# A change to a kernel

A Trainium2 kernel in Tile. Each change is traced through the code before it is run; then its result is given, and at the end why.

## The inputs

From the reference program:

~~~python
D_MODEL = 1024
BATCH = 1
SEQ = 1024
DEPTH = 1
DEC_BATCH = 1
DEC_SEQ = 64
PAST_LEN = 512
CHUNK = 64
N_HEADS_A = 16
N_KV_A = 4
HEAD_DIM_A = 64
GROUP_A = N_HEADS_A // N_KV_A
WINDOW = 128
WINDOW_CHUNKS = WINDOW // CHUNK
BAND = (WINDOW_CHUNKS + 1) * CHUNK
ROT_DIM = HEAD_DIM_A // 4
ROPE_THETA = 500000.0
WIDTH_A = N_HEADS_A * HEAD_DIM_A
KV_WIDTH_A = N_KV_A * HEAD_DIM_A
N_HEADS_B = 8
HEAD_DK_B = 128
HEAD_DV_B = 128
CONV_W = 4
QK_WIDTH_B = N_HEADS_B * HEAD_DK_B
WIDTH_B = N_HEADS_B * HEAD_DV_B
CONV_CH = 2 * QK_WIDTH_B + WIDTH_B
SPLITS = (WIDTH_A, KV_WIDTH_A, KV_WIDTH_A, WIDTH_A, CONV_CH, N_HEADS_B, N_HEADS_B, WIDTH_B, D_MODEL, D_MODEL)
D_IN = sum(SPLITS)
ALPHA = (2.0 * DEPTH) ** 0.25
BETA_INIT = (8.0 * DEPTH) ** -0.25
LN_EPS = 1e-5
RMS_EPS = 1e-6
L2_EPS = 1e-6
NEG_INF = -1e30
kernel_name = "hybrid_swa_sink_gated_deltanet_stream_step"
_first_inputs = setup_inputs
_narrow_inputs = setup_inputs
~~~

The reference program's inputs, by name, type and shape:

~~~text
x_prompt: float32 [1, 1024, 1024]
x_sample: float32 [1, 64, 1024]
cache_attn_k: float32 [1, 128, 4, 64]
cache_attn_v: float32 [1, 128, 4, 64]
state_conv: float32 [1, 3, 3072]
state_delta: float32 [1, 8, 128, 128]
w_in: float32 [1024, 8720]
attn_sinks: float32 [16]
conv_w: float32 [4, 3072]
a_log: float32 [8]
dt_bias: float32 [8]
delta_norm_w: float32 [128]
w_o_attn: float32 [1024, 1024]
w_o_delta: float32 [1024, 1024]
w_out: float32 [1024, 1024]
ln_g: float32 [1024]
ln_b: float32 [1024]
~~~

## The kernel

This version passes the check below. Parts that the changes do not touch are left out, as marked.

~~~python
import itertools
from contextlib import ExitStack, contextmanager, nullcontext
import numpy as np
import concourse.bacc as bacc
import concourse.bass as bass
import concourse.tile as tile
from concourse import mybir
from concourse.bass_utils import run_bass_kernel_spmd
F32 = mybir.dt.float32
F32R = mybir.dt.float32r
I32 = mybir.dt.int32
U8 = mybir.dt.uint8
# ... lines 13 to 17 left out
D = 1024
SEQ = 1024
DEC = 64
NT = SEQ + DEC
KT = 8
PAST = 512
CH = 64
NCH = SEQ // CH + 1
NPAIR = 4
ALPHA = 2.0 ** 0.25
LN_EPS = 1e-5
RMS_EPS = 1e-6
# ... lines 30 to 37 stand in the diff
BLOCKS = (70000, 76000, 52000, 79000)
NORM = 11984
STEP = (2200, 2100, 1450)
PROD = 3672
# ... lines 42 to 48 stand in the diff
        self.nc, self.tc, self.I, self.O = nc, tc, I, O
        self.n = 0
        self.order = EARLY
        self.hp = 0
        self.wn = 0
# ... lines 54 to 57 left out
    def urgent(self):
        tc = self.tc
        p = tc.cur_priority
        tc.cur_priority = self.hp
        yield
        self.hp = tc.cur_priority
        tc.cur_priority = p
    def t(self, pool, shape, tag, dt=F32, bufs=None):
        kw = {} if bufs is None else {"bufs": bufs}
        return pool.tile(shape, dt, tag=tag, name=self.nm(tag), **kw)
    def ps(self, shape=(128, 512)):
        return self.bgp.tile([128, 512], F32, tag="bg", name=self.nm("bg"), bufs=5)
    def pjt(self):
        return self.pjp.tile([128, 512], F32, tag="pj", name=self.nm("pj"), bufs=3)
    def split(self, hi, lo, raw):
        self.nc.scalar.activation(hi, raw, AF.Copy)
        self.nc.vector.tensor_tensor(lo, raw, hi.bitcast(F32), ALU.subtract)
    def rsqrt(self, out, a, tag, w):
# ... lines 76 to 78 left out
        m = out.shape[0]
        ti, tf = ti[:m], tf[:m]
        nc.vector.tensor_scalar(ti, a.bitcast(I32), 1, None, ALU.logical_shift_right)
        nc.vector.tensor_scalar(out.bitcast(I32), ti, -1.0, float(0x5F3759DF), ALU.mult, ALU.add)
        for _ in range(3):
# ... lines 84 to 91 stand in the diff
        tc = self.tc
        need = 0
        base = tc.cur_priority
        lead, rest = base, base + 400_000
        for want in chain:
            lead = tc.cur_priority
            tc.cur_priority = rest
            need += want * scale
            while need > 0:
                n = next(fill, None)
                if n is None:
                    need = 0
                else:
                    need -= n
            rest = tc.cur_priority
            tc.cur_priority = lead
        tc.cur_priority = rest
    @staticmethod
    def drain(work):
        for _ in work:
            pass
    def weights(self, parts=1, also=None):
        nc = self.nc
        with self.urgent():
            raw = self.t(self.wp, [128, KT, 128], "wraw", bufs=2)
            hi = self.t(self.wp, [128, KT, 128], "whi", F32R, bufs=2)
            lo = self.t(self.wp, [128, KT, 128], "wlo", F32R, bufs=2)
            for i in range(parts):
                k = slice(i * KT // parts, (i + 1) * KT // parts)
                nc.sync.dma_start(raw[:, k], self.I["w_tiles"][self.wn][:, k])
# ... lines 122 to 136 left out
    def project(self, evac, edge=False, w=None, soon=False):
        hi, lo = w or self.weights()
        pss = [None] * 3
        if edge:
            for g, (a, n) in enumerate(GROUPS):
                pss[g] = self.ps() if bool(w) == EDGE else self.pjt()
            for i, kt in enumerate(self.order):
                for g, (a, n) in enumerate(GROUPS):
                    yield from self.mm3(pss[g][:, :n], hi, lo, kt, a, n, i == 0, i == KT - 1)
            with self.urgent():
                for g, (a, n) in enumerate(GROUPS):
                    evac(g, a, n, pss[g][:, :n])
        else:
            for g, (a, n) in enumerate(GROUPS):
                ps = self.pjt()
                for kt in range(KT):
                    yield from self.mm3(ps[:, :n], hi, lo, kt, a, n, kt == 0, kt == KT - 1)
                with self.urgent() if soon else nullcontext():
                    evac(g, a, n, ps[:, :n])
    def load_x(self):
        nc = self.nc
        raw = self.t(self.pl, [128, KT, NT], "pl")
        self.ring = [self.t(self.rp, [128, 2, NT], "ring", F32R) for _ in range(KT)]
        self.w0 = []
# ... lines 161 to 167 stand in the diff
            step = 1 if g == 0 else 2
            ks = range(0, KT, step)
            def also(i):
                for k in (2 * i, 2 * i + 1):
                    load(k, step, a, n, nc.sync)
            if g < 2:
                self.w0.append(self.weights(4 if g == 0 else 2, also if g == 0 else None))
            with self.urgent():
                if g > 0:
                    for k in ks:
                        load(k, step, a, n, nc.sync)
                for kt in range(KT):
                    xk = self.ring[kt]
                    self.split(xk[:, 0, a : a + n], xk[:, 1, a : a + n], raw[:, kt, a : a + n])
    def fetch(self, src, raw, order=range(KT)):
        for kt in order:
            self.nc.sync.dma_start(raw[kt], src[kt])
    def refill(self, raw, src, order):
        self.order = order
        self.fetch(src, raw, [k for k in order if k < len(raw)])
        w = self.weights()
        raw = list(raw)
# ... lines 190 to 195 left out
    def reload(self, raw):
        new = []
        for kt in self.order:
            with self.urgent():
                xk = self.t(self.rp, [128, 2, NT], "ring", F32R)
                self.split(xk[:, 0, :], xk[:, 1, :], raw[kt])
            new.append(xk)
        self.ring = [new[self.order.index(kt)] for kt in range(KT)]
    def consts(self):
        nc, I = self.nc, self.I
        cf = self.t(self.cp, [128, 2 * 128 + 2 * 64], "cf")
        nc.sync.dma_start(cf, I["cf"])
        c = lambda i: cf[:, i * 128 : (i + 1) * 128]
        self.ident, self.stru2 = c(0), c(1)
        self.later = self.t(self.cp, [128, 128], "later", F32R)
        nc.scalar.activation(self.later, self.stru2, AF.Copy)
# ... lines 212 to 218 stand in the diff
        nc.sync.dma_start(sm, I["small"])
        self.convw = sm[:, 0:96].rearrange("p (t j) -> p t j", j=4)
        self.sconv = sm[:, 96:168].rearrange("p (t j) -> p t j", j=3)
        self.alog, self.dtb, self.dnw = sm[:, 168:172], sm[:, 172:176], sm[:, 176:177]
        self.sink = sm[:, 177:185].rearrange("p (g u) -> p g u", u=2)
        self.m4, self.m16, self.m32, self.m64 = sm[:, 185:189], sm[:, 189:191], sm[:, 191:195], sm[:, 195:197]
# ... lines 225 to 247 stand in the diff
            ps = self.pjt()
            o = ps[:m, :272]
            for kt in range(KT):
                if t < 8:
                    xh, xl = (self.ring[kt][:, s, t * 128 : t * 128 + m] for s in (0, 1))
                    self.mm(o, xh, hi[:, kt], kt == 0, False)
                    self.mm(o, xl, hi[:, kt], False, False)
                    self.mm(o, xh, lo[:, kt], False, kt == KT - 1)
                else:
                    self.mm(ps[:, :272], rest[:, kt], hi[:, kt], kt == 0, False)
                    self.mm(ps[:, :272], rest[:, kt], lo[:, kt], False, kt == KT - 1)
            nc.scalar.activation(self.V[:m, t, :], ps[:m, :256], AF.Copy)
# ... lines 260 to 268 stand in the diff
        self.mm(sw[:, :144], swap, abt.rearrange("p t c -> p (t c)"))
        sw = sw[:, :144].rearrange("p (t c) -> p t c", c=16)
        gb = self.t(self.rq, [128, 18, 8], "gb")
        g4 = gb.rearrange("p (t two) c -> p t two c", two=2)
        nc.vector.tensor_copy(g4[0:64, :, 0, :], abt[0:64, :, 0:8])
        nc.vector.tensor_copy(g4[64:128, :, 0, :], sw[64:128, :, 8:16])
        nc.vector.tensor_copy(g4[0:64, :, 1, :], sw[0:64, :, 0:8])
        nc.vector.tensor_copy(g4[64:128, :, 1, :], abt[64:128, :, 8:16])
        gbr = gb.rearrange("p c k -> p k c")
        W = [128, 4, NCH]
        tt = lambda s: self.t(self.rq, W, s)
# ... lines 280 to 282 left out
        nc.scalar.activation(ex, aa, AF.Exp, scale=-1.0)
# ... lines 284 to 291 left out
        be = self.t(self.cp, W, "beta")
# ... lines 293 to 298 left out
        ps = self.ps()
        cols = 4 * NCH
        for i, m in enumerate((tri2, self.stru2, onelo, onehi)):
            self.mm(ps[:, i * cols : (i + 1) * cols], m, gf)
        dec = self.t(self.cp, [128, 4, 4, NCH], "dec")
        nc.scalar.activation(dec.rearrange("p a b c -> p (a b c)"), ps[:, : 4 * cols], AF.Exp)
        self.egc, self.kd, egl0, egl1 = (dec[:, i] for i in range(4))
# ... lines 306 to 388 stand in the diff
            dst = (self.gA, self.gB)[i // 8]
            def ev(g, a, n, ps):
                th = self.t(self.mp, [128, 384], "gt", bufs=3)
                nc.scalar.activation(th[:, :n], ps, AF.Tanh, scale=0.5)
                nc.sync.dma_start(dst[i % 8, :, a : a + n], th[:, :n])
            yield from self.project(ev)
# ... lines 395 to 418 stand in the diff
                    nc.vector.tensor_reduce(mx[:, hf, b : b + 1], ps[:, b * 192 + off : b * 192 + off + nk], AX.X, ALU.max)
            else:
                nc.vector.tensor_reduce(mx[:, hf, :nb], ps[:, : 192 * nb].rearrange("p (b k) -> p b k", k=192), AX.X, ALU.max)
        ns = self.nsink[:, 2 * gp : 2 * gp + 2, u, None].to_broadcast([128, 2, nb])
        nc.vector.scalar_tensor_tensor(nm[:, :, :nb], mx[:, :, :nb], -0.125, ns, ALU.mult, ALU.min)
        nc.vector.tensor_tensor(es[:, :, :nb], nm[:, :, :nb], ns, ALU.subtract)
        nc.scalar.activation(es[:, :, :nb], es[:, :, :nb], AF.Exp)
        P = self.t(self.at, [128, 2, 384], "P", bufs=2)
        for hf, ps in enumerate(sc):
            for b, off, k0, nk in spans:
                k = slice(b * 192 + off, b * 192 + off + nk)
# ... lines 430 to 432 left out
        for hf in range(2):
            for b, off, k0, nk in spans:
                k = slice(b * 192 + off, b * 192 + off + nk)
                nc.vector.tensor_scalar(P[:, hf, k], P[:, hf, k], sm[:, hf, b : b + 1], None, ALU.mult)
        return P
    def flip(self, cp, P):
        nc = self.nc
        PT = self.t(self.at, [128, 3, 2, 128], "PT", bufs=2)
        if cp == 0:
            parts = [(1, 128, 64), (2, 256, 128)]
        elif cp == 8:
            parts = [(0, 0, 128), (1, 128, 64)]
        else:
            parts = [(0, 0, 128), (1, 128, 128), (2, 256, 128)]
        for hf in range(2):
            ps = self.pjt() if hf else self.ps()
            for j, c0, w in parts:
                self.tr(ps[:w, j * 128 : (j + 1) * 128], P[:, hf, c0 : c0 + w])
            ev = nc.vector.tensor_copy if hf else nc.scalar.copy
            if 0 < cp < 8:
                ev(PT[:, :, hf, :], ps[:, :384].rearrange("p (j m) -> p j m", m=128))
            else:
                for j, c0, w in parts:
                    ev(PT[:w, j, hf, :], ps[:w, j * 128 : (j + 1) * 128])
        return PT
    def values(self, cp, gp, u, PT, o):
        full, lw, up = slice(0, 128), slice(0, 64), slice(64, 128)
        if cp == 8:
            terms = [[(self.cv, full, 0), (self.V[:, 8], lw, 1)]]
        elif cp == 0:
            terms = [[(self.V[:, 0], lw, 1)], [(self.V[:, 0], full, 2)]]
        else:
            terms = [
                [(self.V[:, cp - 1], full, 0), (self.V[:, cp], lw, 1)],
                [(self.V[:, cp], full, 2), (self.V[:, cp - 1], up, 1)],
            ]
        for b, tl in enumerate(terms):
            for i, (v, p, j) in enumerate(tl):
                for hf in range(2):
                    g = 2 * gp + hf
# ... lines 473 to 496 stand in the diff
            if i < len(units):
                P[units[i]] = self.scores(*units[i])
# ... lines 499 to 504 stand in the diff
                prev = [None]
                def ev(g, a, n, ps, s=s, h=h, ct=ct, prev=prev):
                    pre = self.t(self.bp, [128, 390], "pre", bufs=2)
                    if g == 0:
                        nc.gpsimd.memset(pre[:, 0:3], 0.0)
                    else:
                        nc.gpsimd.tensor_copy(pre[:, 0:3], prev[0][:, 384:387])
                    if g < 2:
                        nc.scalar.activation(pre[:, 3 : 3 + n], ps, AF.Copy)
                        w = n
                    else:
                        nc.scalar.activation(pre[:, 3:259], ps[:, :256], AF.Copy)
                        nc.gpsimd.tensor_copy(pre[:, 259:262], self.sconv[:, ct, :])
                        nc.scalar.activation(pre[:, 262:326], ps[:, 256:320], AF.Copy)
                        w = 323
                        nc.gpsimd.tensor_copy(self.ncv[:, ct, 0, :], pre[:, 256:259])
                        nc.gpsimd.tensor_copy(self.ncv[:, ct, 1, :], pre[:, 323:326])
                    acc = self.t(self.bp, [128, 384], "acc", bufs=2)
                    th = self.t(self.mp, [128, 384], "gt", bufs=3)
                    cw = lambda j: self.convw[:, ct, j : j + 1]
                    nc.scalar.activation(acc[:, :w], pre[:, 0:w], AF.Copy, scale=cw(0))
                    for j in range(1, 4):
                        nc.vector.scalar_tensor_tensor(acc[:, :w], pre[:, j : j + w], cw(j), acc[:, :w], ALU.mult, ALU.add)
                    nc.scalar.activation(th[:, :w], acc[:, :w], AF.Tanh, scale=0.5)
                    for i, m in ((0, n),) if g < 2 else ((0, 256), (259, 64)):
                        c = (a + (i and 256)) // CH
                        o = qkv[:, s, c : c + m // CH, h, :]
# ... lines 532 to 538 stand in the diff
        for h in range(2):
            def ev(g, a, n, ps):
                th = self.t(self.mp, [128, 384], "gt", bufs=3)
                nc.scalar.activation(th[:, :n], ps, AF.Tanh, scale=0.5)
                nc.vector.scalar_tensor_tensor(th[:, :n], th[:, :n], 1.0, ps, ALU.add, ALU.mult)
                nc.sync.dma_start(self.zsd[2 * p + h, :, a : a + n], th[:, :n])
            last = p == NPAIR - 1
            yield from self.project(ev, edge=last and h == 1, soon=last)
    def logs(self, p, grp):
        c0, n = grp
        S = [128, n, 64]
# ... lines 550 to 555 left out
    def decay(self, grp, gm):
        nc = self.nc
        n = grp[1]
        S = [128, n, 64]
        ps = self.ps()
# ... lines 561 to 566 left out
    def products(self, grp, qkv, d, dt):
        nc = self.nc
        c0, n = grp
        cs = slice(c0, c0 + n)
        S = [128, n, 64]
        ps = self.ps()
# ... lines 573 to 582 left out
    def blocks(self, p, d):
        nc = self.nc
        MT = d["MT"]
        W = [128, NCH]
        rk, F, nF, nk = (self.t(self.bp, W, s, bufs=2) for s in ("rk", "F", "nF", "nk"))
# ... lines 588 to 611 left out
        T = tf.rearrange("p (b i j) -> p b i j", b=2, j=16)
# ... lines 613 to 625 left out
    def prep(self, p, grp, qkv, d, e):
        nc = self.nc
        c0, n = grp
        cs = slice(c0, c0 + n)
# ... lines 630 to 635 left out
        def spread(dst, src, m, w):
            S = [128, n, m.shape[1], w]
# ... lines 638 to 650 left out
        B = [128, n, 128]
        spread(X, d["XC"][:, cs], self.m16, 16)
        spread(V, d["UC"][:, cs], self.m16, 16)
        ps = turn(k2)
# ... lines 655 to 664 left out
        ps = turn(v2)
# ... lines 666 to 680 left out
        ps = turn(q2)
# ... lines 682 to 748 left out
    def steps(self, p, qkv, d):
# ... lines 750 to 753 left out
        for gi, (c0, n) in enumerate(CGROUPS):
# ... lines 755 to 763 left out
            self.drain(side)
# ... lines 765 to 770 left out
        rq, ro = (self.t(self.bp, [128, NCH], s, bufs=2) for s in ("rq", "ro"))
# ... lines 772 to 781 left out
        for c0, n in CGROUPS:
# ... lines 783 to 810 left out
            def ev(g, a, n, ps):
                tg = self.t(self.mp, [128, 384], "gt", bufs=3)
                nc.sync.dma_start(tg[:, :n], self.gA[t, :, a : a + n])
                nc.vector.scalar_tensor_tensor(tg[:, :n], tg[:, :n], 1.0, ps, ALU.add, ALU.mult)
                nc.sync.dma_start(self.hA[t, :, a : a + n], tg[:, :n])
            yield from self.project(ev, edge=t in (0, 7), w=None if t else w)
    def out_b(self, w):
# ... lines 818 to 820 left out
        for t in range(8):
            def ev(g, a, n, ps):
                tg = self.t(self.mp, [128, 384], "gt", bufs=3)
                ha = self.t(self.fp, [128, 384], "ha", bufs=2)
                nc.sync.dma_start(ha[:, :n], self.hA[t, :, a : a + n])
                nc.sync.dma_start(tg[:, :n], self.gB[t, :, a : a + n])
                nc.vector.scalar_tensor_tensor(tg[:, :n], tg[:, :n], 1.0, ps, ALU.add, ALU.mult)
                nc.vector.tensor_tensor(self.h[:, t, a : a + n], ha[:, :n], tg[:, :n], ALU.add)
            if t:
                for kt in (t - 1,) if t < 7 else (6, 7):
                    with self.urgent():
                        raw = self.t(self.wp, [128, D], "wraw", bufs=2)
# ... lines 833 to 835 left out
    def final(self):
        nc, I = self.nc, self.I
        whi, wlo = self.wo
        new = []
        for kt in range(KT):
# ... lines 841 to 845 left out
        rest = self.rest(self.t(self.wp, [128, KT, 128], "wlo", F32R, bufs=2), new)
        lng = self.t(self.pl, [128, 2, D], "pl")
        nc.sync.dma_start(lng, I["ln"])
        for t in (0, 1, 2, 3, 8, 4, 5, 6, 7):
# ... lines 850 to 854 left out
            first, last, half = t == 0, t == 7, t == 8
            parts = ((0, 512), (512, 256), (768, 256)) if last else ((0, 512), (512, 512))
            np_ = len(parts)
            pss = [self.ps() if first else self.pjt() for _ in parts]
            order = [(kt, i) for kt in range(KT) for i in range(np_)] if first else [(kt, i) for i in range(np_) for kt in range(KT)]
            for kt, i in order:
                c0, w = parts[i]
                cs = slice(c0, c0 + w)
# ... lines 863 to 877 left out
    def rest(self, dst, ring):
        for kt in range(KT):
            self.nc.gpsimd.tensor_copy(dst[:, kt].rearrange("p (s n) -> p s n", s=2), ring[kt][:, :, NT - 64 :].bitcast(F32))
        return dst
    def layer_norm(self, t, m, r, st, lng, cuts):
# ... lines 883 to 886 left out
        keep = self.tc.keep_in_program_order if cuts > 1 else lambda i: i
        cols = [slice(i * D // cuts, (i + 1) * D // cuts) for i in range(cuts)]
# ... lines 889 to 893 left out
        work = center()
# ... lines 895 to 904 left out
        self.drain(work)
# ... lines 906 to 912 left out
    def fills(self, qkv):
        gates = iter(range(16 - sum(GATES), 16))
# ... lines 915 to 928 left out
        self.pa = [pa[:, k] for k in range(PBW // NT)]
        w = self.refill(self.pa, self.prodA, LATE)
        yield from self.out_a(w)
    def run(self):
        tc = self.tc
        with ExitStack() as es:
            pool = lambda name, **kw: es.enter_context(tc.tile_pool(name=name, bufs=1, **kw))
            self.cp = pool("cp")
            self.tiny = pool("tiny")
            self.rp = es.enter_context(tc.tile_pool(name="rp", bufs=8))
            self.wp = pool("wp")
# ... lines 940 to 962 stand in the diff
                        fill = self.fills(qkv)
                        next(fill)
                        before = iter(())
                        for p in range(NPAIR):
                            while self.ready[p] < READY[0]:
                                next(fill)
                            self.weave(self.both(before, self.ahead(p, qkv[p], D[p])), fill)
                            while self.ready[p] < READY[1]:
                                next(fill)
                            self.weave(self.steps(p, qkv[p], D[p]), fill)
                            before = self.norm(p, qkv[p], D[p])
                        self.weave(before, fill)
                        self.drain(fill)
                        w = self.refill(self.pa, self.prodB, EARLY)
                with tc.tile_pool(name="plc", bufs=2) as self.pl:
                    with tc.tile_pool(name="fp", bufs=1) as self.fp:
                        self.drain(self.out_b(w))
# ... lines 980 to 991 left out
    for gp in range(2):
# ... lines 993 to 995 left out
def tables():
# ... lines 997 to 1000 left out
    rope = np.zeros((128, 2, NT), np.float32)
# ... lines 1002 to 1009 left out
    same = (i[:, None] // 64) == (i[None, :] // 64)
# ... lines 1011 to 1020 left out
    cg = np.concatenate([swap, tri2, onelo, onehi], axis=1)
# ... lines 1022 to 1025 left out
def kernel(x_prompt, x_sample, cache_attn_k, cache_attn_v, state_conv, state_delta, w_in, attn_sinks, conv_w,
# ... lines 1027 to 1034 left out
    cols = kc + qc + [1536 + t for t in qc]
    gates = iter([6672 + 128 * t + ar for t in range(16)])
# ... lines 1037 to 1043 left out
    tiles = [lay(w[:, np.concatenate(cols)], len(cols))]
    tiles.append(lay(a(w_o_attn)[np.concatenate(qc)], 8))
    tiles.append(lay(a(w_o_delta), 8))
    ev, od = np.arange(0, 8, 2), np.arange(1, 8, 2)
    vab = np.concatenate([1280 + np.arange(256), 5632 + ev, 5640 + ev, 5632 + od, 5640 + od])
    rope, cf, cg, masks = tables()
# ... lines 1050 to 1056 left out
    ck = a(cache_attn_k)[0].reshape(128, 2, 2, 64).transpose(2, 3, 1, 0).reshape(128, 2, 128)
    ins = {
        "xT": c(x.T).reshape(KT, 128, NT),
        "x_tok": c(x),
        "w_tiles": c(np.concatenate(tiles, axis=0)),
        "w_vab": c(w[:, vab]).reshape(KT, 128, 272),
        "w_out": c(a(w_out)).reshape(KT, 128, D),
        "rope": rope,
        "cf": cf,
        "cg": cg,
        "masks": masks,
        "small": c(small),
        "cache_k": c(ck),
        "cache_v": c(a(cache_attn_v)[0].reshape(128, 256)),
# ... lines 1071 to 1077 stand in the diff
        Build(nc, tc, I, O).run()
    r = run_bass_kernel_spmd(nc, [ins], core_ids=[0]).results[0]
    y = r["o_y"]
    nk = lambda v: c(v.reshape(2, 64, 2, 128).transpose(3, 2, 0, 1)).reshape(1, 128, 4, 64)
    nv = lambda v: v.reshape(1, 128, 4, 64)
    nconv = c(r["o_nc"].transpose(2, 3, 1, 0)).reshape(2, 1, 3, 3072)
    return (y[None, :SEQ], y[None, SEQ:], nk(r["o_nkp"]), nv(r["o_nvp"]), nconv[0], r["o_nd"][0][None],
            nk(r["o_nks"]), nv(r["o_nvs"]), nconv[1], r["o_nd"][1][None])
~~~

## The check

Each version is built for the chip and then run in the instruction-level simulator with its race detector on. The run must end, and the outputs must be finite and agree with the reference within bounds. A version can fail by a data race, a semaphore race, a deadlock, NaN or inf, wrong values, a read of memory that it has not written, or a refusal by the build. The simulator fills memory that was never written with NaN and refuses most reads of bytes that still belong to an earlier tile. Tile gives a tile its slot at its first write; tiles of one tag take their slots in the order in which the code first writes them, while other ready work may be reordered; a deadlock over slots is found when the kernel is built.

## Change 1, to the kernel above

~~~diff
--- before.py
+++ after.py
@@ -30,8 +30,10 @@
 L2_EPS = 1e-6
 GROUPS = ((0, 384), (384, 384), (768, 320))
 PBW = 6 * NT
-EARLY, LATE = (0, 1, 2, 3, 4, 5, 6, 7), (2, 3, 4, 5, 6, 7, 0, 1)
+EARLY, LATE, LATER = (0, 1, 2, 3, 4, 5, 6, 7), (2, 3, 4, 5, 6, 7, 0, 1), (4, 5, 6, 7, 0, 1, 2, 3)
 KW = SEQ + 128 + DEC
+HN = NT // 4
+QUARTERS = tuple((i * HN, HN) for i in range(4))
 SWAPMASK = [i + 8 if i < 8 else i - 8 if i < 16 else i for i in range(32)]
 HS = (slice(0, 64), slice(64, 128))
 SHORT = 2310
@@ -42,7 +44,7 @@
 UNIT = 8797
 EDGE = False
 READY = (4, 6)
-GATES = (0, 1, 1, 1)
+GATES = (0, 1, 1, 0)
 CGROUPS = ((0, 4), (4, 4), (8, 4), (12, 4), (16, 1))
 class Build:
     def __init__(self, nc, tc, I, O):
@@ -84,8 +86,8 @@
             nc.vector.tensor_tensor(tf, out, out, ALU.mult)
             nc.vector.scalar_tensor_tensor(tf, tf, -0.5, a, ALU.mult, ALU.mult)
             nc.vector.scalar_tensor_tensor(out, tf, 1.5, out, ALU.add, ALU.mult)
-    def mm(self, o, l, r, start=True, stop=True):
-        self.tc.keep_in_program_order(self.nc.tensor.matmul(o, l, r, start=start, stop=stop))
+    def mm(self, o, l, r, start=True, stop=True, skip=False):
+        self.tc.keep_in_program_order(self.nc.tensor.matmul(o, l, r, start=start, stop=stop, skip_group_check=skip))
     def tr(self, o, x):
         self.tc.keep_in_program_order(self.nc.tensor.transpose(o, x, self.ident))
     def weave(self, chain, fill, scale=1.0):
@@ -161,7 +163,7 @@
         def load(k, step, a, n, q):
             q.dma_start(raw[:, k : k + step, a : a + n], self.I["xT"][k : k + step, :, a : a + n].rearrange("k p n -> p k n"))
         with self.urgent():
-            act = self.t(self.mp, [128, 384], "gt", bufs=3)
+            act = self.t(self.pl, [128, 8], "act")
             nc.gpsimd.memset(act[:, 0:1], 0.0)
             nc.scalar.activation(act[:, 0:1], act[:, 0:1], AF.Copy)
         for g, (a, n) in enumerate(GROUPS):
@@ -212,7 +214,7 @@
         c = lambda i: cf[:, 256 + i * 64 : 256 + (i + 1) * 64]
         self.cmask, self.id64 = (c(i) for i in range(2))
         self.masks = self.t(self.cp, [128, 2, 32], "masks", U8)
-        mf = self.t(self.mp, [128, 2, 32], "gt", bufs=3)
+        mf = self.t(self.pl, [128, 2, 32], "mf")
         nc.sync.dma_start(mf, I["masks"])
         nc.vector.tensor_copy(self.masks, mf)
         sm = self.t(self.cp, [128, 24 * 4 + 24 * 3 + 4 + 4 + 1 + 8 + 12], "sm")
@@ -225,23 +227,128 @@
         self.nsink = self.t(self.cp, [128, 4, 2], "nsink")
         nc.vector.tensor_scalar(self.nsink, self.sink, -1.0, None, ALU.mult)
         self.ncv = self.t(self.cp, [128, 24, 2, 3], "ncv")
+    def sums_x(self):
+        nc = self.nc
+        self.T = {}
+        late = []
+        for k in range(4):
+            xr = self.t(self.vb, [128, 2, NT], "xr", bufs=2)
+            nc.sync.dma_start(xr, self.I["xT"].rearrange("(h k) p n -> k p h n", h=2)[k])
+            xv = xr.rearrange("p k (g h n) -> p k h g n", g=2, h=2)
+            b11, b12, b21, b22 = xv[:, 0, 0], xv[:, 0, 1], xv[:, 1, 0], xv[:, 1, 1]
+            tm = {i: self.t(self.vb, [128, 2, HN], f"tm{i}", bufs=4 if i == 4 else 1) for i in (1, 2, 3, 4)}
+            for i, x, y in ((1, b12, b11), (2, b22, tm[1]), (3, b22, b12), (4, b21, tm[2])):
+                nc.gpsimd.tensor_tensor(tm[i], x, y, ALU.subtract)
+            for i in (2, 1, 3):
+                d = self.T[i, k] = self.t(self.rp2, [128, 2, 2, HN], "ring2", F32R, bufs=12)
+                self.split(d[:, 0], d[:, 1], tm[i])
+            late.append(tm[4])
+        return late
+    def place_last(self, src):
+        for k in range(4):
+            d = self.ring[k].rearrange("p s (g h n) -> p s h g n", g=2, h=2)[:, :, 1]
+            self.split(d[:, 0], d[:, 1], src[k])
+    def restore_x(self):
+        raws = []
+        for j in range(2):
+            raw = self.t(self.wp, [128, 2, 2, HN], "wraw", bufs=2)
+            for k in range(2):
+                src = self.I["xT"][2 * j + k].rearrange("p (g h n) -> p h g n", g=2, h=2)[:, 1]
+                self.nc.sync.dma_start(raw[:, k], src)
+            raws += [raw[:, 0], raw[:, 1]]
+        with self.urgent():
+            self.place_last(raws)
+    def operand(self, name, k, g):
+        if name[0] == "T" and name != "T4":
+            d = self.T[int(name[1]), k]
+            return d[:, 0, g], d[:, 1, g]
+        kt, h = {"B11": (k, 0), "T4": (k, 1), "B21": (4 + k, 0), "B22": (4 + k, 1)}[name]
+        c = slice((2 * g + h) * HN, (2 * g + h + 1) * HN)
+        return self.ring[kt][:, 0, c], self.ring[kt][:, 1, c]
+    def weights7(self):
+        nc = self.nc
+        out = []
+        with self.urgent():
+            raw = []
+            for m in range(2):
+                r = self.t(self.wp, [128, KT, 128], "wraw", bufs=2)
+                nc.sync.dma_start(r, self.I["w_tiles"][self.wn + m])
+                raw.append(r)
+            self.wn += 2
+            a11, a12, a21, a22 = (raw[m][:, 4 * k : 4 * k + 4] for m in range(2) for k in range(2))
+            S = self.t(self.ws, [128, 4, 4, 128], "sums")
+            s1, s2, s3, s4 = (S[:, i] for i in range(4))
+            sub = lambda d, x, y, op: nc.gpsimd.tensor_tensor(d, x, y, op)
+            sub(s1, a21, a22, ALU.add)
+            sub(s2, s1, a11, ALU.subtract)
+            sub(s3, a11, a21, ALU.subtract)
+            sub(s4, a12, s2, ALU.subtract)
+            for i, x in enumerate((a11, a12, s2, s1, s3, a22, s4)):
+                pool, tag, bufs = ((self.wp, "whi", 2), (self.wp, "wlo", 2), (self.ws, "wx", 3))[(0, 1, 2, 0, 1, 2, 2)[i]]
+                w = self.t(pool, [128, KT, 128], tag, F32R, bufs=bufs)
+                self.split(w[:, :4], w[:, 4:], x)
+                out.append((w[:, :4], w[:, 4:]))
+        return out
+    def product(self, ps, w, name, g, first, last):
+        hi, lo = w
+        for k in range(4):
+            xh, xl = self.operand(name, k, g)
+            for i, (l, r) in enumerate(((hi, xh), (hi, xl), (lo, xh))):
+                self.mm(ps[:, :HN], l[:, k], r, first and k == 0 and i == 0, last and k == 3 and i == 2, True)
+                yield HN
+    def stream(self, jobs):
+        nc = self.nc
+        tail = None
+        def keep(ps):
+            u = self.t(self.ws, [128, HN], "u", bufs=4)
+            with self.urgent():
+                nc.scalar.activation(u, ps[:, :HN], AF.Copy)
+            return u
+        for evac in jobs:
+            W = self.weights7()
+            for g in range(2):
+                cols = (2 * g * HN, (2 * g + 1) * HN)
+                A = self.pjt()
+                yield from self.product(A, W[0], "B11", g, True, False)
+                p1 = keep(A)
+                if tail:
+                    yield from tail
+                B = self.pjt()
+                yield from self.product(B, W[1], "B21", g, True, True)
+                evac(0, cols[0], B[:, :HN], p1)
+                yield from self.product(A, W[2], "T2", g, False, False)
+                u2 = keep(A)
+                C = self.pjt()
+                yield from self.product(C, W[3], "T1", g, True, False)
+                yield from self.product(A, W[4], "T3", g, False, False)
+                u3 = keep(A)
+                evac(1, cols[1], C[:, :HN], u3)
+                def rest(evac=evac, W=W, g=g, cols=cols, A=A, C=C, u2=u2):
+                    yield from self.product(A, W[5], "T4", g, False, True)
+                    evac(1, cols[0], A[:, :HN], None)
+                    yield from self.product(C, W[6], "B22", g, False, True)
+                    evac(0, cols[1], C[:, :HN], u2)
+                tail = rest()
+        yield from tail
+    def land(self, dst, ps, add):
+        with self.urgent():
+            if add is None:
+                self.nc.scalar.activation(dst, ps, AF.Copy)
+            else:
+                self.nc.vector.tensor_tensor(dst, ps, add, ALU.add)
     def vab(self):
         nc, I = self.nc, self.I
-        wt = self.t(self.pl, [128, 2, KT, 272], "pl", F32R)
+        wt = self.t(self.vb, [128, 2, KT, 272], "wt", F32R)
         hi, lo = wt[:, 0], wt[:, 1]
         for k in (0, 4):
             wr = self.t(self.wp, [128, 4, 272], "wraw", bufs=2)
             with self.urgent():
                 nc.sync.dma_start(wr, I["w_vab"][k : k + 4].rearrange("k p c -> p k c"))
                 self.split(hi[:, k : k + 4], lo[:, k : k + 4], wr)
-        cg = []
-        for i in range(2):
-            c = self.t(self.mp, [128, 256], "gt", bufs=3)
-            nc.scalar.dma_start(c, I["cg"][:, i * 256 : (i + 1) * 256])
-            cg += [c[:, :128], c[:, 128:]]
         self.V = self.t(self.ap, [128, 9, 256], "V")
-        abt = self.t(self.rq, [128, 9, 16], "abt")
+        abt = self.t(self.ap, [128, 9, 16], "abt")
         rest = self.rest(self.t(self.wp, [128, KT, 128], "whi", F32R, bufs=2), self.ring)
+        late = self.sums_x()
         nc.vector.memset(abt, 0.0)
         for t in range(9):
             m = 128 if t < 8 else 64
@@ -260,9 +367,16 @@
             nc.scalar.activation(abt[:m, t, :], ps[:m, 256:272], AF.Copy)
         for dst, c in ((self.V, slice(0, 256)), (abt, slice(256, 272))):
             nc.vector.tensor_tensor(dst[:m, 8, :], ps[64:128, c], dst[:m, 8, :], ALU.add)
-        return abt, cg
-    def gates(self, abt, cg):
-        nc = self.nc
+        with self.urgent():
+            self.place_last(late)
+        return abt
+    def gates(self, abt):
+        nc = self.nc
+        cg = []
+        for i in range(4):
+            c = self.t(self.rq, [128, 128], f"cg{i}")
+            nc.scalar.dma_start(c, self.I["cg"][:, i * 128 : (i + 1) * 128])
+            cg.append(c)
         swap, tri2, onelo, onehi = cg
         yield 24 * 384
         sw = self.ps()
@@ -306,83 +420,97 @@
         self.egl = (egl0, egl1)
         self.negc = self.t(self.cp, W, "negc")
         nc.vector.tensor_scalar(self.negc, self.egc, -1.0, None, ALU.mult)
-    def rope(self, ps, a, n):
-        nc = self.nc
-        raw, sh = (self.t(self.rq, [128, 384], s, bufs=2)[:, :n] for s in ("rraw", "rsh"))
-        nc.scalar.activation(raw, ps, AF.Copy)
+    def rope(self, raw, sh, a, n):
+        nc = self.nc
         nc.vector.stream_shuffle(sh, raw, SWAPMASK)
         nc.vector.tensor_tensor(sh, sh, self.sinT[:, a : a + n], ALU.mult)
         nc.vector.tensor_tensor(raw, raw, self.cosT[:, a : a + n], ALU.mult)
-        return raw, sh
+    def load_rope(self, pool):
+        cs = self.t(pool, [128, 2, NT], "cs")
+        self.nc.sync.dma_start(cs, self.I["rope"])
+        self.cosT, self.sinT = cs[:, 0], cs[:, 1]
     def branch_a_keys(self):
         nc, I = self.nc, self.I
-        self.kpp = kp = self.tc.tile_pool(name="kp", bufs=1)
-        self.kT = self.t(kp.__enter__(), [128, 2, KW], "kT")
-        nc.sync.dma_start(self.kT[:, :, SEQ : SEQ + 128], I["cache_k"])
         self.cv = self.t(self.ap, [128, 256], "cv")
         nc.sync.dma_start(self.cv, I["cache_v"])
-        self.rqp = rq = self.tc.tile_pool(name="rq", bufs=1)
-        self.rq = rq.__enter__()
-        cs = self.t(self.rq, [128, 2, NT], "cs")
-        nc.sync.dma_start(cs, I["rope"])
-        self.cosT, self.sinT = cs[:, 0], cs[:, 1]
+        self.load_rope(self.pl)
+        def put(gp, src, dst):
+            n = src.shape[-1]
+            for s, part in enumerate(self.key_parts(src)):
+                nc.sync.dma_start(self.k_d[s, gp][:, dst : dst + n], part.bitcast(F32))
         for g, (a, n) in enumerate(GROUPS):
             for gp in range(2):
                 ps = self.ps()[:, :n]
                 for kt in range(KT):
                     self.drain(self.mm3(ps, *self.w0[gp], kt, a, n, kt == 0, kt == KT - 1))
-                raw, sh = self.rope(ps, a, n)
+                raw, sh = (self.t(self.pl, [128, 384], x, bufs=2)[:, :n] for x in ("rraw", "rsh"))
+                nc.scalar.activation(raw, ps, AF.Copy)
+                self.rope(raw, sh, a, n)
+                nc.vector.tensor_tensor(raw, raw, sh, ALU.add)
                 w = min(n, SEQ - a)
-                for o, c in ((a, slice(0, w)), (SEQ + 128, slice(w, n))):
-                    if c.stop > c.start:
-                        nc.vector.tensor_tensor(self.kT[:, gp, o : o + c.stop - c.start], raw[:, c], sh[:, c], ALU.add)
-        nc.sync.dma_start(self.O["o_nkp"], self.kT[:, :, SEQ - 128 : SEQ])
-        nc.sync.dma_start(self.O["o_nks"], self.kT[:, :, KW - 128 : KW])
-    def spread_keys(self):
-        with self.tc.tile_pool(name="kt2", bufs=1) as pool:
-            for gp in range(2):
-                parts = [self.t(pool, [128, KW], s, F32R) for s in ("khi", "klo")]
-                self.split(*parts, self.kT[:, gp])
-                for s in range(2):
-                    self.nc.sync.dma_start(self.k_d[s, gp], parts[s].bitcast(F32))
-                yield
-        self.kpp.__exit__(None, None, None)
-        self.load_keys(self.kp, slice(0, SEQ))
-        yield
-    def load_keys(self, dst, cols):
-        for s in range(2):
-            for hf in range(2):
-                for half in HS:
-                    self.nc.sync.dma_start(dst[half, s, hf].bitcast(F32), self.k_d[s, :, HS[hf], cols].rearrange("g r x -> r g x"))
-    def branch_a_project(self, gates):
-        nc = self.nc
-        for t in range(8):
-            if t % 2 == 0:
-                q = self.t(self.pl, [128, 2, NCH, 2, CH], "pl", F32R)
-            def ev(g, a, n, ps):
-                raw, sh = self.rope(ps, a, n)
+                put(gp, raw[:, :w], a)
+                if g == 2:
+                    put(gp, raw[:, w:], SEQ + 128)
+                    nc.sync.dma_start(self.O["o_nkp"][:, gp], raw[:, w - 128 : w])
+                    nc.sync.dma_start(self.O["o_nks"][:, gp, 64:128], raw[:, w:])
+        ck = self.t(self.pl, [128, 2, 128], "ck")
+        nc.sync.dma_start(ck, I["cache_k"])
+        for gp in range(2):
+            put(gp, ck[:, gp], SEQ)
+        nc.sync.dma_start(self.O["o_nks"][:, :, 0:64], ck[:, :, 64:128])
+    def key_parts(self, src):
+        n = src.shape[-1]
+        parts = [self.t(self.pl, [128, 384], x, F32R, bufs=2)[:, :n] for x in ("khi", "klo")]
+        self.split(*parts, src)
+        return parts
+    def load_keys(self, gp, c0, n):
+        k = self.t(self.at, [128, 2, 2, 256], "keys", F32R, bufs=2)
+        for half in HS:
+            src = self.k_d[:, gp, :, c0 : c0 + n].rearrange("s (h r) x -> r s h x", h=2)
+            self.nc.sync.dma_start(k[half, :, :, :n].bitcast(F32), src)
+        return k
+    def front(self, gates):
+        nc = self.nc
+        self.done = False
+        def query(j):
+            def ev(m, a, ps, add):
+                raw, sh = (self.t(self.rq, [128, HN], x, bufs=2) for x in ("rraw", "rsh"))
+                self.land(raw, ps, add)
+                self.rope(raw, sh, a, HN)
                 nc.vector.tensor_tensor(raw, raw, sh, ALU.add)
-                self.split(*(q[:, s, a // CH : (a + n) // CH, t % 2] for s in range(2)), raw.rearrange("p (c i) -> p c i", i=CH))
-            work = self.project(ev)
-            if t == 0:
-                self.weave(gates, work)
-            self.drain(work)
-            if t % 2:
-                nc.sync.dma_start(self.qd[t // 2].rearrange("s p x -> p s x"), q.rearrange("p s c i q -> p s (c i q)").bitcast(F32))
-        self.rqp.__exit__(None, None, None)
-        self.sz = self.t(self.pl, [128, KT, NT], "pl")
-        self.kp = self.t(self.pl, [128, 2, 2, 2, SEQ], "pl", F32R)
-        keys = self.spread_keys()
-        for t in range(8):
-            def ev(g, a, n, ps):
-                th = self.t(self.mp, [128, 384], "gt", bufs=3)
-                nc.scalar.activation(th[:, :n], ps, AF.Tanh, scale=0.5)
-                nc.vector.scalar_tensor_tensor(self.sz[:, t, a : a + n], th[:, :n], 1.0, ps, ALU.add, ALU.mult)
-            self.drain(self.project(ev))
-            next(keys, None)
+                q = self.t(self.rq, [128, 2, HN], "qsp", F32R, bufs=2)
+                self.split(q[:, 0], q[:, 1], raw)
+                dst = self.qd[j].rearrange("s p (m n) -> p s m n", m=2)[:, :, m, a : a + HN]
+                nc.sync.dma_start(dst, q.bitcast(F32))
+            return ev
+        def gate(dst, t, silu):
+            def ev(m, a, ps, add):
+                src = ps
+                if add is not None:
+                    src = self.t(self.ws, [128, HN], "gs", bufs=5)
+                    self.land(src, ps, add)
+                th = self.t(self.ws, [128, HN], "gs", bufs=5)
+                nc.scalar.activation(th, src, AF.Tanh, scale=0.5)
+                if silu:
+                    nc.vector.scalar_tensor_tensor(th, th, 1.0, src, ALU.add, ALU.mult)
+                nc.sync.dma_start(dst[t + m, :, a : a + HN], th)
+            return ev
+        def jobs():
+            for j in range(4):
+                yield query(j)
+            for j in range(4):
+                yield gate(self.zA, 2 * j, True)
+            self.done = True
+            for i in range(0, 16 - sum(GATES), 2):
+                yield gate((self.gA, self.gB)[i // 8], i % 8, False)
+        work = self.stream(jobs())
+        self.weave(gates, work)
+        while not self.done:
+            next(work)
         nc.sync.dma_start(self.O["o_nvp"], self.V[:, 7, :])
         nc.sync.dma_start(self.O["o_nvs"][0:64], self.cv[64:128, :])
         nc.sync.dma_start(self.O["o_nvs"][64:128], self.V[0:64, 8, :])
+        return work
     def gate_project(self, tiles):
         nc = self.nc
         for i in tiles:
@@ -395,24 +523,27 @@
     def scores(self, cp, gp, u):
         nc = self.nc
         if cp == 8:
-            spans = [(0, 0, 0, 192)]
+            spans, window = [(0, 0, 0, 192)], (SEQ, 192)
         elif cp == 0:
-            spans = [(0, 128, 0, 64), (1, 64, 0, 128)]
+            spans, window = [(0, 128, 0, 64), (1, 64, 0, 128)], (0, 128)
         else:
-            c = 2 * cp
-            spans = [(0, 0, (c - 2) * 64, 192), (1, 0, (c - 1) * 64, 192)]
+            spans, window = [(0, 0, 0, 192), (1, 0, 64, 192)], (128 * (cp - 1), 256)
+        if u == 0:
+            self.keys = self.load_keys(gp, *window)
         nb = len(spans)
         mx, nm, es, sm = (self.t(self.at, [128, 2, 2], s, bufs=2) for s in ("mx", "nm", "es", "smm"))
-        keys = self.ks if cp == 8 else self.kp
+        keys = self.keys
         sc = [self.ps() for _ in range(2)]
-        q = self.t(self.at, [128, 2, 256], "q", F32R, bufs=3)
+        q = self.t(self.at, [128, 2, 2, 2, 64], "q", F32R, bufs=2)
         for s in range(2):
-            src = self.qd[2 * gp + u, s].rearrange("(h r) x -> r h x", h=2)
-            nc.sync.dma_start(q[HS[s], :, : 128 * nb].bitcast(F32), src[:, :, 256 * cp : 256 * cp + 128 * nb])
+            src = self.qd[2 * gp + u, s].rearrange("(h r) (m n) -> r m h n", h=2, m=2)
+            for m in range(2):
+                c = src[:, m, :, 128 * cp : 128 * cp + 64 * nb].rearrange("r h (b i) -> r h b i", i=64)
+                nc.sync.dma_start(q[HS[s], :, :nb, m].bitcast(F32), c)
         for b, off, k0, nk in spans:
             for hf in range(2):
                 for s in range(2):
-                    self.mm(sc[hf][:, b * 192 + off : b * 192 + off + nk], q[:, hf, 128 * b : 128 * b + 128], keys[:, s, hf, gp, k0 : k0 + nk], s == 0, s == 1)
+                    self.mm(sc[hf][:, b * 192 + off : b * 192 + off + nk], q[:, hf, b].rearrange("p m i -> p (m i)"), keys[:, s, hf, k0 : k0 + nk], s == 0, s == 1)
         for hf, ps in enumerate(sc):
             if cp == 0:
                 for b, off, k0, nk in spans:
@@ -473,24 +604,23 @@
                     self.mm(o[b][HS[hf], 128 * u : 128 * u + 128], v[p, g * 64 : g * 64 + 64], PT[p, j, hf], i == 0, i == len(tl) - 1)
     def attention(self):
         nc = self.nc
-        self.ks = self.t(self.at, [128, 2, 2, 2, KW - SEQ], "ks", F32R)
-        self.load_keys(self.ks, slice(SEQ, KW))
         units = [(cp, gp, u) for cp in range(9) for gp in range(2) for u in range(2)]
         P, PT, o = {}, {}, None
         for i in range(len(units) + 2):
             if i > 1:
                 cp, gp, u = unit = units[i - 2]
                 n = 1 if cp == 8 else 2
+                cols = slice(128 * cp, 128 * cp + 64 * n)
                 if u == 0:
                     o = [self.ps() for _ in range(n)]
+                    z = self.t(self.at, [128, 4, 128], "z", bufs=2)[:, :, : 64 * n]
+                    nc.sync.dma_start(z, self.zA[4 * gp : 4 * gp + 4, :, cols].rearrange("t p n -> p t n"))
                 self.values(cp, gp, u, PT.pop(unit), o)
                 if u == 1:
-                    s = self.sz[:, 4 * gp : 4 * gp + 4, 128 * cp : 128 * cp + 64 * n].rearrange("p t (b q) -> p t b q", q=64)
+                    s = z.rearrange("p t (b q) -> p t b q", q=64)
                     for b in range(n):
                         nc.vector.tensor_tensor(s[:, :, b], o[b][:, :256].rearrange("p (t q) -> p t q", q=64), s[:, :, b], ALU.mult)
-                    if gp == 1 and cp in (3, 7, 8):
-                        lo, hi = {3: (0, 512), 7: (512, 1024), 8: (1024, NT)}[cp]
-                        nc.sync.dma_start(self.prodA[:, :, lo:hi].rearrange("t p n -> p t n"), self.sz[:, :, lo:hi])
+                    nc.sync.dma_start(self.prodA[4 * gp : 4 * gp + 4, :, cols].rearrange("t p n -> p t n"), z)
             if 0 < i <= len(units):
                 unit = units[i - 1]
                 PT[unit] = self.flip(unit[0], P.pop(unit))
@@ -499,6 +629,7 @@
             yield UNIT
     def pair_project(self, p, qkv):
         nc = self.nc
+        self.order = LATER if p == 0 else EARLY
         for s in range(3):
             for h in range(2):
                 ct = 8 * s + 2 * p + h
@@ -532,7 +663,7 @@
                         v = lambda x: x[:, i : i + m].rearrange("p (c t) -> p c t", t=CH)
                         nc.vector.scalar_tensor_tensor(o, v(th), 1.0, v(acc), ALU.add, ALU.mult)
                     prev[0] = pre
-                yield from self.project(ev)
+                yield from self.project(ev, edge=p + s + h == 0)
                 self.ready[p] += 1
     def zb_project(self, p):
         nc = self.nc
@@ -940,23 +1071,30 @@
             self.pjp = pool("pjp", space=PSUM)
             self.bgp = pool("bgp", space=PSUM)
             dp = pool("dp", space=DRAM)
-            self.prodA, self.prodB, self.gA, self.gB, self.zsd, self.hA = (
-                dp.tile([8, 128, NT], F32, tag=s, name=s) for s in ("prodA", "prodB", "gA_d", "gB_d", "zs_d", "hA_d"))
+            self.prodA, self.prodB, self.gA, self.gB, self.zsd, self.hA, self.zA = (
+                dp.tile([8, 128, NT], F32, tag=s, name=s) for s in ("prodA", "prodB", "gA_d", "gB_d", "zs_d", "hA_d", "zA_d"))
             self.k_d = dp.tile([2, 2, 128, KW], F32, tag="k_d", name="k_d")
             self.qd = dp.tile([4, 2, 128, 2 * NT], F32, tag="q_d", name="q_d")
             self.hp = tc.cur_priority
             tc.cur_priority = self.hp + 1_000_000
-            with tc.tile_pool(name="mp", bufs=1) as self.mp:
-                with tc.tile_pool(name="pla", bufs=2) as self.pl:
+            scope = lambda name: tc.tile_pool(name=name, bufs=1)
+            with scope("ap") as self.ap:
+                with scope("pla") as self.pl:
                     self.load_x()
                     self.consts()
-                    with tc.tile_pool(name="ap", bufs=1) as self.ap:
-                        self.branch_a_keys()
-                        self.branch_a_project(self.gates(*self.vab()))
-                        gates = self.gate_project(range(16 - sum(GATES)))
-                        with tc.tile_pool(name="at", bufs=1) as self.at:
-                            self.weave(self.attention(), gates)
-                        self.drain(gates)
+                    self.branch_a_keys()
+                with scope("rp2") as self.rp2:
+                    with scope("vb") as self.vb:
+                        abt = self.vab()
+                    with scope("ws") as self.ws:
+                        with scope("rq") as self.rq:
+                            self.load_rope(self.rq)
+                            work = self.front(self.gates(abt))
+                        with scope("at") as self.at:
+                            self.weave(self.attention(), work)
+                            self.drain(work)
+                        self.restore_x()
+            with tc.tile_pool(name="mp", bufs=1) as self.mp:
                 with tc.tile_pool(name="plb", bufs=2) as self.plb:
                     with tc.tile_pool(name="bp", bufs=1) as self.bp:
                         qkv, D = {}, [{} for _ in range(NPAIR)]
@@ -1071,7 +1209,7 @@
         "state_delta": c(a(state_delta)[0]),
         "ln": c(np.broadcast_to(np.stack([a(ln_g), a(ln_b)])[None], (128, 2, D))),
     }
-    nc = bacc.Bacc("TRN2", target_bir_lowering=False, num_devices=1)
+    nc = bacc.Bacc("TRN2", target_bir_lowering=False, num_devices=1, dynamic_dma_scratch_size=1024)
     I = {k: nc.dram_tensor(k, v.shape, mybir.dt.from_np(v.dtype), kind="ExternalInput").ap() for k, v in ins.items()}
     O = {k: nc.dram_tensor(k, s, F32, kind="ExternalOutput").ap() for k, s in OUTS.items()}
     with tile.TileContext(nc) as tc:
~~~

### Trace

1. The hunks in order.
   - Constants: `LATER`, `HN = 272`, `QUARTERS`; `GATES` sum goes from 3 to 2.
   - `mm` gains `skip_group_check`.
   - `load_x`, `consts`: `act` and `mf` move to `pla`.
   - New `sums_x`, `place_last`, `restore_x`, `operand`, `weights7`, `product`, `stream`, `land`: a seven-product block scheme using tags `ring2`, `xr`, `tm1..4`, `sums`, `wx`, `u`, and PSUM tag `pj`.
   - `vab`, `gates`: `wt`, `abt`, `cg` change pools.
   - `rope`, `branch_a_keys`, `key_parts`, `load_keys`: keys go to `k_d` in pieces and come back by window.
   - `front` replaces `branch_a_project`; `zA` is a new DRAM tile.
   - `scores`, `attention`: new layout of `q`, `keys`, `z`.
   - `pair_project`: edge on the first projection, order `LATER`.
   - `run`: new scopes. The DMA scratch shrinks to 1024.

2. Is the algebra right? `tm1 = b12-b11`, `tm2 = b22-tm1`, `tm3 = b22-b12`, `tm4 = b21-tm2`. Weights are a11, a12, s2, s1, s3, a22, s4. `A` holds P1 = a11·b11. `B` = a12·b21, so `evac(0, cols[0], B, p1)` gives C11. `A` then adds s2·T2 (u2), then s3·T3 (u3). `C` = s1·T1, and with u3 gives C22. In `rest`, `A` adds a22·(b21-T2), the negated product that C21 needs. `C` adds s4·b22, and with u2 gives C12. All four blocks come out right.

3. Do the operands hold the right bytes? `place_last(late)` writes T4 into the h=1 quarters of `ring[0..3]` after the reads in `vab`. `operand` takes B11 from (k,0), B21 from (4+k,0) and B22 from (4+k,1), none of them overwritten. B12 occurs only inside T1 and T3, already built from `xr`. `restore_x` rewrites the same quarters from `xT` before `pair_project`, with k = 2j+k matching `raws`. Closed.

4. Keys. For g = 2, w = 256: `put(raw[:, :256], 768)` and `put(raw[:, 256:], 1152)`; the cache goes to 1024..1151. All 1216 columns are written. Windows: cp = 0 reads 0..127; cp = 4 reads 384..639, with spans at 0 and 64; cp = 8 reads 1024..1215. These equal the old columns. `q` receives m-major blocks, matching the old order of two heads by 64 tokens.

5. Is `zA` written before it is read, since `done` becomes true before the last z job's tail? `done` is set when the first gate job is fetched; the tail then covers tiles 6 and 7, columns 544 upward. Attention reaches those at cp 4, after about sixteen weave turns of 32 to 33 fill steps. The tail is traced by then, so the DRAM dependency exists.

6. Space while `at` is open: ring 69632, ring2 52224, wp 2·4352+16384 = 25088, ap 10816, ws 8192+12288+4352+5440 = 30272, at 8192+4096+6144+6144+4096+256 = 28928, printed cp tiles about 5200. The sum is about 222160 bytes against 229376-1024 = 228352, some 6 KB spare; `tiny` is left out, so this stays open only by that amount. The `vb` stage is lower.

7. Is a partial sum readable mid-group? `keep(A)` reads by ScalarE, and later matmuls have start False. The PSUM page of the Trainium skill allows a synchronised read in the middle of a group, and the bank holds only this group. Evacuations have one PSUM input. GpSimd operands are all SBUF.

8. How many `pj` slots does `stream` hold at a yield? `pjt` has `bufs=3`. For each g the order is: B11 into the new `A` (steps 1-12), the old tail's T4 into the old `A` (13-24), the old B22 into the old `C` (25-36), B21 into `B` (37-48), T2 (49-60), T1 into `C` (61-72), T3 (73-84). From step 1 to 24 the old `A`, the old `C` and the new `A` are all live: three slots. The old `A` cannot be released before `evac(1, cols[0], A[:, :HN], None)`, which follows step 24's matmul. By itself `stream` fits: `B` comes after the tail.

9. Does anything woven with it need a fourth slot? `gates` shows only `self.ps()`. But `flip`, which lies outside every hunk, has `ps = self.pjt() if hf else self.ps()`, and its transposes go through `tr`, which calls `keep_in_program_order` just as `mm` does. The old `project` held one `pj` tile at a time outside its edge case. The question is whether a flip is traced within steps 1-24.

10. Hand run of `self.weave(self.attention(), work)`. The loop `while not self.done` stops at the first yield of the first gate job: position 1. `UNIT` = 8797, each fill step yields 272.
    - i = 0: scores only, `bg` tiles. Then need 8797: 33 steps, need -179, position 34.
    - i = 1: flip of unit 0. Position 34 has the new `A` and old `C` live; one slot is free. Then need 8618: 32 steps, need -86, position 66.
    - i = 2: position 66, `A` and `C` live; one slot is free. Then need 8711: 32·272 = 8704 is short, so 33 steps, position 99, i.e. step 15 of the next group.
    - i = 3: flip of unit 2. Step 15: the new `A` is written, the old `A` has three of its twelve T4 matmuls done, and the old `C` still awaits B22. All three slots are taken.

11. Could the slot come free anyway? The first write of the fourth `pj` tile is the hf = 1 transpose. It needs the old `A`, old `C` or new `A` released. Each has matmuls traced after that transpose, and both sides are held in program order on TensorE. Priorities from `weave` and `urgent` do not reorder them. The transpose waits for a release, the release waits for matmuls behind the transpose: a cycle on every schedule.

12. Remaining places. `whi`, `wlo` and `wx` rotate without a cycle: the next W[5] and W[6] are needed only after the old tail. The `pair_project` edge takes three of five `bg` tiles with no chain woven yet. The host tile order and `fills` are left out.

13. Weighing: arithmetic, addressing and printed space hold. The slot cycle at i = 3 follows from printed counts and is certain, and it would be met while the kernel is built, before any value exists. The forecast is a deadlock over the `pj` slots.

Verdict before the run: it deadlocks (chance of passing: 7 in 100).

### Result

The version deadlocked.

~~~text
DeadlockException: Deadlock detected!
Tile wlo_567_3676 (needed by I-3677, InstActivation from kernel.py::75) is waiting for a slot of tag 'wlo' of pool 'wp' (bufs=2); all of that tag's slots are held by wlo_459_3103, wlo_462_3112.
Tile wraw_666_4213 (needed by I-4214, InstDMACopy from kernel.py::275) is waiting for a slot of tag 'wraw' of pool 'wp' (bufs=2); all of that tag's slots are held by wraw_563_3664, wraw_564_3666.
Tile wx_568_3679 (needed by I-3680, InstActivation from kernel.py::75) is waiting for a slot of tag 'wx' of pool 'ws' (bufs=3); all of that tag's slots are held by wx_460_3106, wx_463_3115, wx_464_3118.
Tile keys_582_3751 (needed by I-3752, InstDMACopy from kernel.py::470) is waiting for a slot of tag 'keys' of pool 'at' (bufs=2); all of that tag's slots are held by keys_501_3323, keys_536_3521.
Tile q_558_3623 (needed by I-3624, InstDMACopy from kernel.py::542) is waiting for a slot of tag 'q' of pool 'at' (bufs=2); all of that tag's slots are held by q_524_3430, q_543_3530.
Tile whi_569_3682 (needed by I-3683, InstActivation from kernel.py::75) is waiting for a slot of tag 'whi' of pool 'wp' (bufs=2); all of that tag's slots are held by whi_461_3109, whi_566_3673.
Tile pj_517_3419 (needed by I-3420, InstMatmult from kernel.py::92) is waiting for a slot of tag 'pj' of pool 'pjp' (bufs=3); all of that tag's slots are held by pj_465_3121, pj_494_3297, pj_513_3388.
Tile z_615_3934 (needed by I-3935, InstDMACopy from kernel.py::617) is waiting for a slot of tag 'z' of pool 'at' (bufs=2); all of that tag's slots are held by z_532_3504, z_578_3730.
If the tiles on a line above must be live at the same time, raise bufs= for their tag or give some of them another tag.
  line 1215, in kernel: with tile.TileContext(nc) as tc:
~~~

## Trying a fix

Steps 8 to 11 found it: pj_465 is the old A, pj_494 the old C and pj_513 the new A, and pj_517 is the flip at i = 3. The other lines queue behind it. The flip needs PSUM outside `pj`; `bg` has room, and the stream's order stays.

~~~diff
--- before.py
+++ after.py
@@ -577,5 +577,5 @@
             parts = [(0, 0, 128), (1, 128, 128), (2, 256, 128)]
         for hf in range(2):
-            ps = self.pjt() if hf else self.ps()
+            ps = self.ps()
             for j, c0, w in parts:
                 self.tr(ps[:w, j * 128 : (j + 1) * 128], P[:, hf, c0 : c0 + w])
~~~

With both halves in `bg`, attention no longer asks for a `pj` slot, and the stream alone fits three. In `bg`, two `o` tiles stay live beside two flip or score tiles: four of five. A flip tile is released by its own copy, traced before the next `bg` tile, so no cycle remains. Bank count is unchanged. The risks are SBUF space, which rests on left-out lines, and a fault in values or a DMA pattern that the build error hid. Chance of passing: 77 in 100.

The patched version was refused by the build.

~~~text
ValueError: Unable to balance aps with more than 3 dims for APs keys_466_3130 and k_d_82 with shapes [64, 4, 1, 128] and [64, 2, 2, 128]; aps [[1024, 64], [256, 4], [1, 1], [1, 128]] and [[1216, 64], [311296, 2], [77824, 2], [1, 128]]
  Generated at kernel.py:470
  line 1215, in kernel: with tile.TileContext(nc) as tc:
~~~

### A second try, on top of the first

The first fault is gone: the unpatched version held the same keys copy and stopped earlier, over slots; now a build refusal that the deadlock hid shows. For `keys_466_3130` the window is n = 128. The tile's s and h steps, 512 and 256, merge into [256, 4]; in `k_d` s steps 311296 and h 77824, so no merge is possible, and the copy needs 64 by 2 by 2 by 128: four dims against three. A repair has to supply three-dim copies, so `load_keys` copies each s by itself. The query load has the same slip: for two blocks `q[HS[s], :, :nb, m]` merges h and b into [128, 4], while `qd` keeps h at 139264 and runs b into 128 elements. Their common form is 64 by 2 by 2 by 64, so it is cut by block.

~~~diff
--- before.py
+++ after.py
@@ -467,6 +467,7 @@
         k = self.t(self.at, [128, 2, 2, 256], "keys", F32R, bufs=2)
         for half in HS:
-            src = self.k_d[:, gp, :, c0 : c0 + n].rearrange("s (h r) x -> r s h x", h=2)
-            self.nc.sync.dma_start(k[half, :, :, :n].bitcast(F32), src)
+            for s in range(2):
+                src = self.k_d[s, gp, :, c0 : c0 + n].rearrange("(h r) x -> r h x", h=2)
+                self.nc.sync.dma_start(k[half, s, :, :n].bitcast(F32), src)
         return k
     def front(self, gates):
@@ -539,6 +540,7 @@
             src = self.qd[2 * gp + u, s].rearrange("(h r) (m n) -> r m h n", h=2, m=2)
             for m in range(2):
-                c = src[:, m, :, 128 * cp : 128 * cp + 64 * nb].rearrange("r h (b i) -> r h b i", i=64)
-                nc.sync.dma_start(q[HS[s], :, :nb, m].bitcast(F32), c)
+                for b in range(nb):
+                    c0 = 128 * cp + 64 * b
+                    nc.sync.dma_start(q[HS[s], :, b, m].bitcast(F32), src[:, m, :, c0 : c0 + 64])
         for b, off, k0, nk in spans:
             for hf in range(2):
~~~

Each keys copy is now 64 by 2 by n and each query copy 64 by 2 by 64, three dims on both sides, over the same bytes as before. The other printed copies of the change need at most three. No tile or slot is added; a window takes four key copies and a unit up to eight query copies. What remains is a fault in values or a race that no run has yet reached. Chance of passing: 80 in 100.

The patched version passed the check.

The run confirms that both faults are gone for the check; the patched version was not run on a chip. The patch cures them and keeps the seven-product scheme. It gives up the `pj` slot for the second half of each flip, which now shares `bg` with scores and outputs, and the single copies for keys and queries. No run tested the query hunk alone, so its need is not proven. No other place to mend shows.

## Why change 1 failed

A slot that is asked for inside a program-ordered stream must not wait for users that come later in that stream. `mm` and `tr` both call `keep_in_program_order`, and the first message bears the rule out. Before the change, the gate projection woven with attention used the non-edge `project`, which held one `pj` tile across a yield, so `flip` found a slot.

The second rule comes from the second message: after merging, and with their last runs brought to one length, neither side of a DMA copy may need more than three dims. The changed keys load gathered the hi and lo parts and two heads in one copy with rows and columns. Its tile merges parts and heads, the DRAM side cannot and has four dims. That fault was there from the start of the change, but the build stopped at the slots first. One copy per part brings it to three. By the same count the query load has four dims for two blocks and three after the cut by block.

On a chip. The build stops while the instructions are being ordered, so no program exists and nothing reaches a chip.

The trace in hindsight. Steps 8 to 11 decided the first fault, and they hold.

The second fault escaped the trace. Step 4 compared which columns the new key and query copies move, and that comparison stands, but nothing counted the dims of a copy on its two sides. Step 13 then let addressing pass as a whole.

Step 12 cleared `whi`, `wlo` and `wx`. They appear in the first message, but only as later waits, and the patched version keeps those tags and counts. Step 6 left space open by `tiny`; the patched version builds. The algebra of step 2 and the mid-group reads of step 7 also stand in the patched version. Step 3 is wrong where it says that B12 occurs only inside T1 and T3: `tm2` subtracts `tm1`, and `tm4` subtracts `tm2`, so B12 is inside T2 and T4 too. All four are built from `xr`, so its conclusion stands.

To carry over. When a producer woven with other work begins to keep several PSUM tiles live across its yields, add up every woven user of that tag, unchanged helpers such as `flip` included, at each yield position against `bufs`. If both sides are kept in program order on TensorE, a slot that is missing while every holder still has matmuls to come in that order is a cycle. For each new DMA, also merge the dims of both sides, bring their last runs to one length and count the dims of each side: right bytes are not enough when one needs more than three.
